# Twelve-pair weight ring: relocated scratch buffers, bias loads moved to the sync queue, and a reordered expert step

A Trainium2 kernel in raw Bass, reviewed for correctness before it was run.

## The reference

~~~python
import jax
import jax.numpy as jnp
from jax import lax
import numpy as np
D_MODEL = 1024
BATCH = 1
SEQ = 256
DEPTH = 1
RET_HEADS = 4
RET_DK = 64
RET_DV = 128
RET_CHUNK = 128
RET_THETA = 10000.0
MOBA_HEADS = 8
MOBA_DH = 64
MOBA_BLOCK = 256
MOBA_TOPK = 3
MOBA_Q_CHUNK = 16
ROPE_THETA = 500000.0
ROPE_DIM = MOBA_DH // 4
RET_QK_W = RET_HEADS * RET_DK
RET_V_W = RET_HEADS * RET_DV
MOBA_W = MOBA_HEADS * MOBA_DH
D_MIX = RET_V_W + MOBA_W
D_IN = 2 * RET_QK_W + 2 * RET_V_W + 3 * MOBA_W
SPLITS = [int(v) for v in np.cumsum([RET_QK_W, RET_QK_W, RET_V_W, RET_V_W, MOBA_W, MOBA_W])]
N_EXPERTS = 32
TOP_K = 4
D_EXPERT = D_MODEL
SWIGLU_LIMIT = 7.0
SWIGLU_ALPHA = 1.702
MOE_BLOCK = 256
RMS_EPS = 1e-5
GN_EPS = 1e-6
NEG_INF = -1e30
kernel_name = "hybrid_retention_moba_moe_layer"
def rms_norm(x, w):
    xf = x.astype(jnp.float32)
    y = xf * lax.rsqrt(jnp.mean(xf * xf, axis=-1, keepdims=True) + RMS_EPS)
    return (y * w.astype(jnp.float32)).astype(x.dtype)
def rotary(x, pos, rot_dim, theta):
    half = rot_dim // 2
    inv_freq = theta ** (-2.0 * jnp.arange(half, dtype=jnp.float32) / rot_dim)
    ang = pos.astype(jnp.float32)[:, None] * inv_freq[None, :]
    cos = jnp.cos(ang)[None, :, None, :]
    sin = jnp.sin(ang)[None, :, None, :]
    xf = x.astype(jnp.float32)
    x1 = xf[..., :half]
    x2 = xf[..., half:rot_dim]
    out = jnp.concatenate([x1 * cos - x2 * sin, x1 * sin + x2 * cos, xf[..., rot_dim:]], axis=-1)
    return out.astype(x.dtype)
def retention(q, k, v):
    b, s, h, dk = q.shape
    dv = v.shape[-1]
    c = RET_CHUNK
    nc = s // c
    to_chunks = lambda t: t.reshape(b, nc, c, h, t.shape[-1]).transpose(0, 3, 1, 2, 4).astype(jnp.float32)
    qc = to_chunks(q)
    kc = to_chunks(k) * (dk ** -0.5)
    vc = to_chunks(v)
    log_g = jnp.log1p(-jnp.exp2(-5.0 - jnp.arange(h, dtype=jnp.float32)))
    idx = jnp.arange(c, dtype=jnp.float32)
    rel = idx[:, None] - idx[None, :]
    decay = jnp.where(rel >= 0, jnp.exp(log_g[:, None, None] * jnp.maximum(rel, 0.0)), 0.0)
    scores = jnp.einsum("bhcnd,bhcmd->bhcnm", qc, kc) * decay[:, None]
    inner = jnp.einsum("bhcnm,bhcme->bhcne", scores, vc)
    zeta = jnp.exp(log_g[:, None] * (c - 1.0 - idx))
    chunk_state = jnp.einsum("bhcmd,bhcme->bhcde", kc * zeta[:, None, :, None], vc)
    chunk_decay = jnp.exp(log_g * c)[:, None, None]
    def step(r, u):
        return chunk_decay * r + u, r
    _, r_prev = lax.scan(step, jnp.zeros((b, h, dk, dv), jnp.float32), chunk_state.transpose(2, 0, 1, 3, 4))
    r_prev = r_prev.transpose(1, 2, 0, 3, 4)
    xi = jnp.exp(log_g[:, None] * (idx + 1.0))
    cross = jnp.einsum("bhcnd,bhcde->bhcne", qc * xi[:, None, :, None], r_prev)
    return (inner + cross).transpose(0, 2, 3, 1, 4).reshape(b, s, h, dv)
def moba_attention(q, k, v):
    b, h, s, d = q.shape
    nb = -(-s // MOBA_BLOCK)
    sp = nb * MOBA_BLOCK
    pad = [(0, 0), (0, 0), (0, sp - s), (0, 0)]
    q = jnp.pad(q, pad)
    k = jnp.pad(k, pad)
    v = jnp.pad(v, pad)
    kb = k.reshape(b, h, nb, MOBA_BLOCK, d)
    vb = v.reshape(b, h, nb, MOBA_BLOCK, d)
    k_mean = jnp.mean(kb.astype(jnp.float32), axis=3)
    gate = jnp.einsum("bhsd,bhnd->bhsn", q.astype(jnp.float32), k_mean)
    q_blk = jnp.arange(sp) // MOBA_BLOCK
    fully_past = jnp.arange(nb)[None, :] < q_blk[:, None]
    gate = jnp.where(fully_past, gate, NEG_INF)
    k_sel = max(1, min(MOBA_TOPK, nb - 1))
    _, sel = lax.top_k(gate, k_sel)
    nq = sp // MOBA_Q_CHUNK
    qs = q.reshape(b, h, nq, MOBA_Q_CHUNK, d).transpose(2, 0, 1, 3, 4)
    sels = sel.reshape(b, h, nq, MOBA_Q_CHUNK, k_sel).transpose(2, 0, 1, 3, 4)
    gather = jax.vmap(jax.vmap(lambda blocks, ids: blocks[ids]))
    scale = d ** -0.5
    key_in_blk = jnp.arange(MOBA_BLOCK)
    slot_ids = jnp.arange(k_sel)
    def query_chunk(args):
        ci, q_c, sel_c = args
        q0 = ci * MOBA_Q_CHUNK
        blk = q0 // MOBA_BLOCK
        k_own = lax.dynamic_index_in_dim(kb, blk, axis=2, keepdims=False)
        v_own = lax.dynamic_index_in_dim(vb, blk, axis=2, keepdims=False)
        k_g = gather(kb, sel_c)
        v_g = gather(vb, sel_c)
        s_own = jnp.einsum("bhqd,bhld->bhql", q_c, k_own, preferred_element_type=jnp.float32) * scale
        q_in_blk = q0 % MOBA_BLOCK + jnp.arange(MOBA_Q_CHUNK)
        s_own = jnp.where(key_in_blk[None, :] <= q_in_blk[:, None], s_own, NEG_INF)
        s_sel = jnp.einsum("bhqd,bhqkld->bhqkl", q_c, k_g, preferred_element_type=jnp.float32) * scale
        s_sel = jnp.where((slot_ids < blk)[:, None], s_sel, NEG_INF)
        n_sel = k_sel * MOBA_BLOCK
        logits = jnp.concatenate([s_sel.reshape(b, h, MOBA_Q_CHUNK, n_sel), s_own], axis=-1)
        p = jax.nn.softmax(logits, axis=-1)
        p_sel = p[..., :n_sel].reshape(b, h, MOBA_Q_CHUNK, k_sel, MOBA_BLOCK).astype(v.dtype)
        p_own = p[..., n_sel:].astype(v.dtype)
        return (jnp.einsum("bhqkl,bhqkld->bhqd", p_sel, v_g, preferred_element_type=jnp.float32)
                + jnp.einsum("bhql,bhld->bhqd", p_own, v_own, preferred_element_type=jnp.float32))
    out = lax.map(query_chunk, (jnp.arange(nq), qs, sels))
    return out.transpose(1, 2, 0, 3, 4).reshape(b, h, sp, d)[:, :, :s]
def clamped_swiglu(u):
    gate, lin = jnp.split(u, 2, axis=-1)
    gate = jnp.minimum(gate, SWIGLU_LIMIT)
    lin = jnp.clip(lin, -SWIGLU_LIMIT, SWIGLU_LIMIT)
    return gate * jax.nn.sigmoid(SWIGLU_ALPHA * gate) * (lin + 1.0)
def moe_ffn(h, w_router, b_router, w1, b1, w2, b2):
    n, d = h.shape
    logits = jnp.dot(h, w_router, preferred_element_type=jnp.float32) + b_router.astype(jnp.float32)
    top_logit, top_e = lax.top_k(logits, TOP_K)
    gate = jax.nn.softmax(top_logit, axis=-1)
    n_pairs = n * TOP_K
    e_flat = top_e.reshape(n_pairs)
    order = jnp.argsort(e_flat).astype(jnp.int32)
    e_sorted = e_flat[order]
    counts = jnp.bincount(e_flat, length=N_EXPERTS).astype(jnp.int32)
    padded = (counts + MOE_BLOCK - 1) // MOE_BLOCK * MOE_BLOCK
    start = jnp.cumsum(counts) - counts
    pad_end = jnp.cumsum(padded)
    pad_start = pad_end - padded
    dest = pad_start[e_sorted] + jnp.arange(n_pairs, dtype=jnp.int32) - start[e_sorted]
    n_blocks = -(-n_pairs // MOE_BLOCK) + N_EXPERTS
    slot_pair = jnp.full((n_blocks * MOE_BLOCK,), n_pairs, dtype=jnp.int32).at[dest].set(order)
    slot_tok = slot_pair // TOP_K
    slot_gate = jnp.concatenate([gate.reshape(n_pairs), jnp.zeros((1,), gate.dtype)])[slot_pair]
    block_expert = jnp.minimum(
        jnp.searchsorted(pad_end, jnp.arange(n_blocks, dtype=jnp.int32) * MOE_BLOCK, side="right"),
        N_EXPERTS - 1)
    h_pad = jnp.concatenate([h, jnp.zeros((1, d), h.dtype)], axis=0)
    def expert_block(acc, xs):
        tok, g, e = xs
        u = jnp.dot(h_pad[tok], w1[e], preferred_element_type=jnp.float32) + b1[e]
        y = jnp.dot(clamped_swiglu(u).astype(h.dtype), w2[e], preferred_element_type=jnp.float32) + b2[e]
        return acc.at[tok].add(y * g[:, None]), None
    acc, _ = lax.scan(expert_block, jnp.zeros((n + 1, d), jnp.float32),
                      (slot_tok.reshape(n_blocks, MOE_BLOCK), slot_gate.reshape(n_blocks, MOE_BLOCK), block_expert))
    return acc[:n].astype(h.dtype)
def setup_inputs(seed: int = 0) -> dict:
    key = jax.random.key(seed)
    ks = jax.random.split(key, 13)
    f32 = jnp.float32
    nrm = lambda k, shape, scale: jax.random.normal(k, shape, f32) * scale
    return {
        "x": nrm(ks[0], (BATCH, SEQ, D_MODEL), 1.0),
        "norm1_w": 1.0 + nrm(ks[1], (DEPTH, D_MODEL), 0.02),
        "w_in": nrm(ks[2], (DEPTH, D_MODEL, D_IN), D_MODEL ** -0.5),
        "ret_norm_w": 1.0 + nrm(ks[3], (DEPTH, RET_V_W), 0.02),
        "w_out": nrm(ks[4], (DEPTH, D_MIX, D_MODEL), D_MIX ** -0.5),
        "norm2_w": 1.0 + nrm(ks[5], (DEPTH, D_MODEL), 0.02),
        "w_router": nrm(ks[6], (DEPTH, D_MODEL, N_EXPERTS), D_MODEL ** -0.5),
        "b_router": nrm(ks[7], (DEPTH, N_EXPERTS), 0.01),
        "w1": nrm(ks[8], (DEPTH, N_EXPERTS, D_MODEL, 2 * D_EXPERT), D_MODEL ** -0.5),
        "b1": nrm(ks[9], (DEPTH, N_EXPERTS, 2 * D_EXPERT), 0.01),
        "w2": nrm(ks[10], (DEPTH, N_EXPERTS, D_EXPERT, D_MODEL), D_EXPERT ** -0.5),
        "b2": nrm(ks[11], (DEPTH, N_EXPERTS, D_MODEL), 0.01),
        "final_norm_w": 1.0 + nrm(ks[12], (D_MODEL,), 0.02),
    }
def reference(x, norm1_w, w_in, ret_norm_w, w_out, norm2_w, w_router, b_router, w1, b1, w2, b2, final_norm_w):
    b, s, d = x.shape
    pos = jnp.arange(s)
    for i in range(DEPTH):
        h = rms_norm(x, norm1_w[i])
        proj = jnp.dot(h, w_in[i])
        rq, rk, rv, rg, mq, mk, mv = jnp.split(proj, SPLITS, axis=-1)
        rq = rotary(rq.reshape(b, s, RET_HEADS, RET_DK), pos, RET_DK, RET_THETA)
        rk = rotary(rk.reshape(b, s, RET_HEADS, RET_DK), pos, RET_DK, RET_THETA)
        ret = retention(rq, rk, rv.reshape(b, s, RET_HEADS, RET_DV))
        mu = jnp.mean(ret, axis=-1, keepdims=True)
        var = jnp.mean(jnp.square(ret - mu), axis=-1, keepdims=True)
        ret = ((ret - mu) * lax.rsqrt(var + GN_EPS)).reshape(b, s, RET_V_W) * ret_norm_w[i].astype(jnp.float32)
        ret = (jax.nn.silu(rg.astype(jnp.float32)) * ret).astype(x.dtype)
        mq = rotary(mq.reshape(b, s, MOBA_HEADS, MOBA_DH), pos, ROPE_DIM, ROPE_THETA).transpose(0, 2, 1, 3)
        mk = rotary(mk.reshape(b, s, MOBA_HEADS, MOBA_DH), pos, ROPE_DIM, ROPE_THETA).transpose(0, 2, 1, 3)
        mv = mv.reshape(b, s, MOBA_HEADS, MOBA_DH).transpose(0, 2, 1, 3)
        moba = moba_attention(mq, mk, mv).transpose(0, 2, 1, 3).reshape(b, s, MOBA_W).astype(x.dtype)
        x = x + jnp.dot(jnp.concatenate([ret, moba], axis=-1), w_out[i])
        h2 = rms_norm(x, norm2_w[i]).reshape(b * s, d)
        x = x + moe_ffn(h2, w_router[i], b_router[i], w1[i], b1[i], w2[i], b2[i]).reshape(b, s, d)
    return rms_norm(x, final_norm_w)
_drawn_inputs = setup_inputs
def setup_inputs(seed=0):
    import zlib
    import numpy as np
    out = dict(_drawn_inputs(seed))
    spreads = {}
    factors = {'b1': 8.0, 'b2': 8.0, 'final_norm_w': 2.884}
    for name, (base, spread) in spreads.items():
        noise = np.random.default_rng([zlib.crc32(name.encode()), seed]).standard_normal(out[name].shape)
        drawn = base * np.exp(spread * noise) if base else spread * noise
        out[name] = jnp.asarray(drawn.astype(out[name].dtype))
    for name, factor in factors.items():
        out[name] = (out[name] * factor).astype(out[name].dtype)
    return out
~~~

## The kernel before

This version passed the check below.

Parts that the change does not touch are left out, as marked.

~~~python
import concourse.bass as bass
from concourse import mybir
from contextlib import ExitStack
F32 = mybir.dt.float32
BF16 = mybir.dt.bfloat16
I32 = mybir.dt.int32
ALU = mybir.AluOpType
ACT = mybir.ActivationFunctionType
AX = mybir.AxisListType
P = 128
SEQ = 256
T = SEQ // P
D = 1024
C = D // P
RET_HEADS, RET_DK, RET_DV = 4, 64, 128
MOBA_HEADS, MOBA_DH, MOBA_ROPE = 8, 64, 16
D_IN = 3072
E = 32
TOPK = 4
F = 1024
SLOTS = 64
ROUNDS = SEQ // SLOTS
BANK = 512
LIMIT, ALPHA = 7.0, 1.702
RMS_EPS, GN_EPS = 1e-5, 1e-6
SLOTS_1M = 22
SLOT_COLS = 2048
PAIRS = SLOTS_1M // 2
WIN_COLS = SLOT_COLS // C
WIN_CHUNKS = D_IN // WIN_COLS
WOUT_CHUNKS = C // 2
HEAD_CHUNKS = WIN_CHUNKS + WOUT_CHUNKS
W1_CHUNKS = C // 2
W2_CHUNKS = C // 4
STEP_CHUNKS = W1_CHUNKS + W2_CHUNKS
ROUND_CHUNKS = E * STEP_CHUNKS
PEEL = 9
UNROLL = 11
ITERS = (E - PEEL - 1) // UNROLL
TURNS = UNROLL * STEP_CHUNKS // PAIRS
LAST = E - 1
assert PEEL + ITERS * UNROLL + 1 == E and TURNS * PAIRS == UNROLL * STEP_CHUNKS
SENTINEL = 3.0e38
LT_BANK, LOGIT_BANK = (3, 0), (1, 4)
WARM_TOPK, WARM_PLACE = 24, 16
WARM_X, WARM_WIN = 32, 48
RQ, RK, RV, RG, MQ, MK, MV = 0, 256, 512, 1024, 1536, 2048, 2560
CHUNK_COL = [MQ, MK, MQ + 256, MK + 256, MV, MV + 256, RQ, RK, RV, RV + 256, RG, RG + 256]
FIRST_ORDER = [0, 1, 2, 3, 4, 5, 10, 6, 8, 7, 9]
WOUT_ORDER = [2, 3, 0, 1]
KEPT_PARTS = [("ident", P), ("slot", 2 * SLOTS), ("row", E)]
HEAD_PARTS = [("before", P), ("causal", P), ("decay", RET_HEADS * SEQ), ("ret_cos", T * RET_DK), ("ret_sin", T * RET_DK),
              ("moba_cos", T * MOBA_ROPE), ("moba_sin", T * MOBA_ROPE)]
KEPT_COLS = sum(n for _, n in KEPT_PARTS)
HEAD_COLS = sum(n for _, n in HEAD_PARTS)
LATE_PARTS = [("wr", C * E), ("logits", T * (E + TOPK)), ("marked", T * (E + TOPK)), ("expl", T * E), ("brb", E)]
def col(e):
    return slice(e, e + 1) if isinstance(e, int) else bass.ds(e, 1)
def half_cols(half):
    return slice(half * BANK, (half + 1) * BANK)
def local_expert(i, j):
    return i * UNROLL + j
def step_chunks(j):
    return W1_CHUNKS if j == 0 else W2_CHUNKS if j == E else STEP_CHUNKS
# ... lines 65 to 74 left out
def layer_kernel(nc, x, norm1_w, w_in, ret_norm_w, w_out, norm2_w, w_router, b_router,
# ... lines 76 to 83 left out
    with ctx:
        def sb(name, shape, dt=F32):
            return ctx.enter_context(nc.sbuf_tensor(name, shape, dt))
        def sem(name):
            return ctx.enter_context(nc.semaphore(name))
        ctx.enter_context(nc.allow_non_contiguous_dma(reason="norm weights, one element per partition and tile"))
        PS = ctx.enter_context(nc.psum_tensor("PS", [P, 8 * BANK], F32))
        def bank(b, n=1):
            return PS[:, b * BANK:(b + n) * BANK]
        ring = sb("ring", [P, SLOTS_1M, SLOT_COLS])
        cst = sb("cst", [P, KEPT_COLS])
        resid = sb("resid", [P, T, D])
        work = sb("work", [P, 12 * SEQ + 4 * 3 * P])
        nat_flat = ring[:, HEAD_CHUNKS:HEAD_CHUNKS + 3, :].rearrange("p s n -> p (s n)")
        nat = nat_flat.rearrange("p (t n) -> p t n", t=T)
        mixT = ring[:, HEAD_CHUNKS + 3, :].rearrange("p (c n) -> p c n", c=C)
        hT = ring[:, HEAD_CHUNKS + 4, :].rearrange("p (t c n) -> p t c n", t=T, c=C)
        head_cst = ring[:, HEAD_CHUNKS + 5, 0:HEAD_COLS]
        late = sb("late", [P, BANK])
        n1w = sb("n1w", [P, C])
        n2w = sb("n2w", [P, C])
        stat = sb("stat", [P, 64])
        gn_rstd = sb("gn_rstd", [P, T * RET_HEADS])
        top = sb("top", [P, T, 8])
        gates = sb("gates", [P, T, E])
        member = sb("member", [P, T, E], BF16)
        before_w = sb("before_w", [P, P], BF16)
        ones_w = sb("ones_w", [P, P], BF16)
# ... lines 112 to 132 left out
        bn = c_at["expl"][:, 0:T * RET_HEADS * 6].rearrange("p (g s) -> p g s", s=6)
        gn = c_at["expl"][:, T * RET_HEADS * 6:T * RET_HEADS * 8].rearrange("p (g s) -> p g s", s=2)
        resid_v = resid[:, :, :].rearrange("p t (q i s) -> p t q s i", q=C // 2, s=2)
        def x_cols(t, c):
            return resid_v[:, t, c // 2, c % 2, :]
        decay = c_at["decay"].rearrange("p (h n) -> p h n", h=RET_HEADS)
        slot_id = c_at["slot"]
        row_id = c_at["row"]
        ret_cos = c_at["ret_cos"].rearrange("p (t d) -> p t d", t=T)
        ret_sin = c_at["ret_sin"].rearrange("p (t d) -> p t d", t=T)
        moba_cos = c_at["moba_cos"].rearrange("p (t d) -> p t d", t=T)
        moba_sin = c_at["moba_sin"].rearrange("p (t d) -> p t d", t=T)
        qkT = work[:, 0:12 * SEQ].rearrange("p (i n) -> p i n", n=SEQ)
        prob = work[:, 3072:3840].rearrange("p (s n) -> p s n", s=2)
        probT = work[:, 3840:4608].rearrange("p (s n) -> p s n", s=2)
        decayed = prob
        retw = nat[:, 0, MQ:MQ + 512]
        ret = nat[:, :, RQ:RQ + 512]
        h2T = work[:, 0:2048].rearrange("p (t c n) -> p t c n", t=T, c=C)
        lT = work[:, 3072:3328].rearrange("p (t n) -> p t n", t=T)
        b1_sb = work[0:2 * E, 3328:4352]
        b2_sb = work[2 * E:3 * E, 3328:4352]
        dump = work[:, 2048:2048 + D]
        dump_end = work[:, 1280:1280 + D]
        fnw = ring[:, 2 * (ROUND_CHUNKS % PAIRS), 0:D]
        gh = work[:, 0:512].rearrange("p (c s) -> p c s", c=C)
        pick = work[:, 512:640].rearrange("p (t s) -> p t s", t=T)
        pickg = work[:, 640:896].rearrange("p (t s) -> p t s", t=T)
        putb = work[:, 896:1152]
        bsel = work[0:2 * E, 1152:1216]
        g_sb = work[:, 1280:1792]
        a_sb = work[:, 1792:2304]
        s_sb = work[:, 2304:2816]
        aT = work[:, 2816:3328].rearrange("p (c n) -> p c n", c=4)
        gx = late[:, :]
        y_sb = late[:, :]
        scr = sb("scr", [P, 256])
        gsig = nat[:, :, MK:MK + 512]
        gatesT = scr[2 * E:3 * E, 0:SEQ]
        head_full = [sem(f"head_full{s}") for s in range(HEAD_CHUNKS)]
        pair_full = [sem(f"pair_full{d}") for d in range(PAIRS)]
        chunk_used = sem("chunk_used")
        x_in = [sem(f"x_in{t}") for t in range(T)]
        cst_in = sem("cst_in")
        ident_in = sem("ident_in")
        n1w_in = sem("n1w_in")
        small_in = sem("small_in")
        fnw_in = sem("fnw_in")
        warm_w_ready = sem("warm_w_ready")
        warm = sem("warm")
        retw_in = sem("retw_in")
        late_in = sem("late_in")
        out_done = sem("out_done")
        sumsq_ready = sem("sumsq_ready")
        var_ready = sem("var_ready")
        std_ready = sem("std_ready")
        rstd_ready = sem("rstd_ready")
        xT_done = sem("xT_done")
        hT_ready = sem("hT_ready")
        nat_ready = sem("nat_ready")
        roped = sem("roped")
        qkT_done = sem("qkT_done")
        qkT_ready = sem("qkT_ready")
        score_done = sem("score_done")
# ... lines 197 to 268 left out
        def _(sp):
            for t in range(T):
                sp.dma_start(resid[:, t, :], x_v[:, t, :]).then_inc(x_in[t], 16)
            for j, col in enumerate(CHUNK_COL):
                dst = ring[:, j, :].rearrange("p (c n) -> p c n", c=C)
                sp.dma_start(dst, win_v[:, :, col:col + WIN_COLS]).then_inc(head_full[j], 16)
            for j, pair in enumerate(WOUT_ORDER):
                s = WIN_CHUNKS + j
                dst = ring[:, s, :].rearrange("p (c n) -> p c n", c=2)
                sp.dma_start(dst, wout_v[:, 2 * pair:2 * pair + 2, :]).then_inc(head_full[s], 16)
            def load(r, i, j, k):
                e, d = local_expert(i, j), pair_of(j, k)
                dst = ring[:, 2 * d:2 * d + 2, :].rearrange("p a n -> p (a n)")
                if j < E and k < W1_CHUNKS:
                    sp.dma_start(dst, w1_v[e, k, :, :]).then_inc(pair_full[d], 16)
                else:
                    sp.dma_start(dst, w2_v[e - 1, down_chunk(j, k), :, :]).then_inc(pair_full[d], 16)
            for g in FIRST_ORDER:
                if g == 10:
                    sp.wait_ge(decayed_ready, RET_HEADS)
                    sp.wait_ge(chunk_used, WIN_CHUNKS)
                elif g == 8:
                    sp.wait_ge(retT_done, 2)
                else:
                    sp.wait_ge(chunk_used, min(2 * g + 2, HEAD_CHUNKS))
                if g < W1_CHUNKS:
                    load(0, 0, 0, g)
                else:
                    load(0, 0, 1 + (g - W1_CHUNKS) // STEP_CHUNKS, (g - W1_CHUNKS) % STEP_CHUNKS)
            def step_loads(r, i, j):
                for k in range(step_chunks(j)):
                    g = place_in_stream(j, k)
                    if g < PAIRS:
                        if isinstance(r, int):
                            continue
                        sp.wait_ge(chunk_used, r * ROUND_CHUNKS + HEAD_CHUNKS)
                    else:
                        sp.wait_ge(chunk_used, r * ROUND_CHUNKS + i * (UNROLL * STEP_CHUNKS)
                                   + (HEAD_CHUNKS + g - PAIRS + 1))
                    load(r, i, j, k)
            run_experts(sp, step_loads, 0)
            sp.wait_ge(most_ready, 1)
            most_v = sp.value_load(most_i[0:1, 0:1], min_val=0, max_val=SEQ)
            with sp.If(most_v > SLOTS):
                with sp.Fori(1, ROUNDS) as r:
                    run_experts(sp, step_loads, r)
                sp.wait_ge(chunk_used, ROUNDS * ROUND_CHUNKS + HEAD_CHUNKS)
            sp.wait_ge(chunk_used, ROUND_CHUNKS + HEAD_CHUNKS - PAIRS + 1)
            sp.dma_start(fnw, final_norm_w.rearrange("(a n) -> a n", a=1).broadcast_to([P, D])).then_inc(fnw_in, 16)
            for k in range(2 * T):
                t, cols = k // 2, half_cols(k % 2)
                sp.wait_ge(out_ready, k + 1)
                sp.dma_start(out_v[:, t, cols], resid[:, t, cols]).then_inc(out_done, 16)
            sp.wait_ge(out_done, 16 * 2 * T)
        @block.gpsimd
        def _(pool):
            pool.wait_ge(qkT_done, 4)
            pool.dma_start(retw, ret_norm_w.broadcast_to([P, 512])).then_inc(retw_in, 16)
            pool.wait_ge(probT_ready, MOBA_HEADS)
            pool.wait_ge(pv_done, 4)
            pool.wait_ge(ret_done, RET_HEADS)
            for v in range(2):
                pool.dma_start(b1_sb[v * E:(v + 1) * E, :], b1[0, :, v * F:(v + 1) * F]).then_inc(late_in, 16)
            pool.dma_start(b2_sb, b2[0, :, :]).then_inc(late_in, 16)
            pool.wait_ge(late_in, 48)
        @block.scalar
        def _(act):
            act.dma_start(ident, consts[:, 0:P]).then_inc(ident_in, 16)
            act.dma_start(n1w[:, :], norm1_w.rearrange("l (c p) -> p (l c)", p=P)).then_inc(n1w_in, 16)
            act.dma_start(head_cst, consts[:, KEPT_COLS:]).then_inc(cst_in, 16)
            act.dma_start(cst[:, P:], consts[:, P:KEPT_COLS]).then_inc(small_in, 16)
            for q in range(C // 2):
                act.dma_start(n2w[:, 2 * q:2 * q + 2], norm2_w[0, 2 * q * P:2 * (q + 1) * P]
                              .rearrange("(p s) -> p s", s=2)).then_inc(small_in, 16)
            act.dma_start(brb, b_router.broadcast_to([P, E])).then_inc(small_in, 16)
            act.dma_start(wr.rearrange("p (q s) n -> p q (s n)", s=2),
                          w_router.rearrange("l (q p s) n -> p (l q) (s n)", p=P, s=2)).then_inc(small_in, 16)
            act.wait_ge(warm, 1)
            nc.scalar.activation(stat[:, 63:64], stat[:, 62:63], ACT.Sqrt)
            for t in range(T):
                act.wait_ge(x_in[t], 16)
                if t:
                    act.wait_ge(sumsq_ready, t)
                nc.scalar.activation(work[:, 0:D], resid[:, t, :], ACT.Square, scale=1.0 / 32.0,
                                     accum_out=stat[:, t:t + 1]).then_inc(sumsq_ready, 1)
            act.wait_ge(var_ready, 1)
            nc.scalar.activation(stat[:, 4:6], stat[:, 2:4], ACT.Sqrt).then_inc(std_ready, 1)
            def take_proj(j):
                act.wait_ge(chunk_used, j + 1)
                c0 = CHUNK_COL[j]
                for t in range(T):
                    ins = nc.scalar.activation(nat[:, t, c0:c0 + WIN_COLS],
                                               bank(4 + j % 2)[:, t * WIN_COLS:(t + 1) * WIN_COLS], ACT.Copy,
                                               scale=stat[:, 6 + t:7 + t])
                ins.then_inc(nat_ready, 1)
            def exps(g):
                for h in (2 * g, 2 * g + 1):
# ... lines 366 to 386 left out
            for t in range(T):
                nc.scalar.activation(gsig[:, t, :], nat[:, t, RG:RG + 512], ACT.Sigmoid).then_inc(siglu_ready, 1)
            act.wait_ge(gnvar_ready, 1)
            nc.scalar.activation(gn_rstd[:, :], gn_rstd[:, :], ACT.Sqrt).then_inc(gnstd_ready, 1)
# ... lines 391 to 395 left out
                                             ACT.Copy).then_inc(h2T0_ready, 1)
                act.wait_ge(x2_ready, t + 1)
                act.wait_ge(sumsq_ready, T + t)
                nc.scalar.activation(dump, resid[:, t, :], ACT.Square, scale=1.0 / 32.0,
                                     accum_out=stat[:, t:t + 1]).then_inc(sumsq_ready, 1)
                act.wait_ge(var_ready, 2 + t)
                nc.scalar.activation(stat[:, 4 + t:5 + t], stat[:, 2 + t:3 + t], ACT.Sqrt).then_inc(std_ready, 1)
            for t in range(T):
                act.wait_ge(top_ready, 1)
                nc.scalar.activation(expl[:, t, :], logits[:, t, 0:E], ACT.Exp,
                                     bias=stat[:, 20 + t:21 + t]).then_inc(topexp_ready, 1)
            def take_rows(n):
                act.wait_ge(rows_done, n)
                nc.scalar.activation(gx, bank(4), ACT.Copy).then_inc(rows_ready, 1)
            def expert_act(r, i, j):
                n = r * E + local_expert(i, j)
                if j < E:
                    act.wait_ge(gate_ready, n + 1)
                    nc.scalar.activation(s_sb, g_sb, ACT.Sigmoid, scale=ALPHA).then_inc(sig_ready, 1)
                if j < LAST:
                    take_rows(n + 1)
                if j > 0:
                    act.wait_ge(chunk_used, down_done(j, n))
                    nc.scalar.activation(y_sb, bank(5), ACT.Copy).then_inc(y_ready, 1)
                if j < E:
# ... lines 421 to 442 left out
        def _(dve):
            steps = [0]
            def link(ins):
                steps[0] += 1
                ins.then_inc(dve_step, 1)
                dve.wait_ge(dve_step, steps[0])
            nc.vector.memset(ones_w[:, :], 1.0).then_inc(warm_w_ready, 1)
# ... lines 450 to 454 left out
            for b in range(4):
                t, c0 = b // 2, 4 * (b % 2)
                dve.wait_ge(xT_done, b + 1)
                nc.vector.tensor_tensor(hT[:, t, c0:c0 + 4, :], bank(b).rearrange("p (c n) -> p c n", c=4),
                                        w_cols(n1w, c0), ALU.mult).then_inc(hT_ready, 1)
            dve.wait_ge(sumsq_ready, T)
            nc.vector.tensor_scalar(stat[:, 2:4], stat[:, 0:2], RMS_EPS, None, ALU.add).then_inc(var_ready, 1)
# ... lines 462 to 466 left out
            def rope(j):
# ... lines 468 to 475 left out
                for t in range(T):
# ... lines 477 to 485 left out
                    if t == 0:
                        link(ins)
                ins.then_inc(roped, 1)
            def take_qkT(i, tile):
                dve.wait_ge(qkT_done, i + 1)
                nc.vector.tensor_copy(qkT[:, tile:tile + 2, :],
                                      bank(6).rearrange("p (i n) -> p i n", i=2)).then_inc(qkT_ready, 1)
            def mask_max(g):
                for h in (2 * g, 2 * g + 1):
# ... lines 495 to 506 left out
                    nc.vector.tensor_scalar(stat[:, 8 + 2 * (h % 2):10 + 2 * (h % 2)], m, -MOBA_DH ** -0.5, None,
                                            ALU.mult).then_inc(negmax_ready, 1)
            def normalise(g):
                for h in (2 * g, 2 * g + 1):
# ... lines 511 to 516 left out
                    nc.vector.tensor_scalar(prob[:, h % 2, P:3 * P], prob[:, h % 2, P:3 * P], r[:, 1:2], None,
                                            ALU.mult).then_inc(prob_ready, 1)
            def take_probT(g):
                for h in (2 * g, 2 * g + 1):
                    dve.wait_ge(probT_done, h + 1)
                    nc.vector.tensor_copy(probT[:, h % 2, :], bank(2 if h % 2 == 0 else 7)[:, 0:3 * P]
                                          ).then_inc(probT_ready, 1)
            def take_pv(g):
                dve.wait_ge(pv_done, g + 1)
                nc.vector.tensor_copy(mixT[:, 4 + g, :], bank(3)[:, 0:SEQ]).then_inc(pv_taken, 1)
            rope(0)
            rope(1)
# ... lines 529 to 553 left out
            take_pv(3)
            for h in range(RET_HEADS):
                dve.wait_ge(rscore_done, h + 1)
                if h >= 2:
                    dve.wait_ge(ret_done, h - 1)
                s = bank(6 + h % 2)
                nc.vector.tensor_tensor(decayed[:, h % 2, 0:SEQ], s[:, 0:SEQ], decay[:, h, :], ALU.mult)
                nc.vector.tensor_tensor(decayed[:, h % 2, SEQ:SEQ + P], s[:, SEQ:SEQ + P], decay[:, h, 0:P],
                                        ALU.mult).then_inc(decayed_ready, 1)
            dve.wait_ge(retw_in, 16)
            dve.wait_ge(nat_ready, WIN_CHUNKS)
            dve.wait_ge(siglu_ready, T)
            for t in range(T):
                link(nc.vector.tensor_tensor(nat[:, t, RG:RG + 512], nat[:, t, RG:RG + 512], gsig[:, t, :], ALU.mult))
                link(nc.vector.tensor_tensor(nat[:, t, RG:RG + 512], nat[:, t, RG:RG + 512], retw, ALU.mult))
            dve.wait_ge(ret_done, RET_HEADS)
            for t in range(T):
                for h in range(RET_HEADS):
                    nc_in = bank(t)[:, h * RET_DV:(h + 1) * RET_DV]
                    ins = nc.vector.bn_stats(bn[:, t * RET_HEADS + h, :], nc_in)
            link(ins)
            for g in range(T * RET_HEADS):
                ins = nc.vector.bn_aggr(gn[:, g, :], bn[:, g, :])
            link(ins)
            nc.vector.tensor_scalar(gn_rstd[:, :], gn[:, :, 1], GN_EPS, None, ALU.add).then_inc(gnvar_ready, 1)
            dve.wait_ge(gnstd_ready, 1)
            link(nc.vector.reciprocal(gn_rstd[:, :], gn_rstd[:, :]))
            for t in range(T):
                for h in range(RET_HEADS):
# ... lines 583 to 587 left out
                nc.vector.tensor_tensor(ret[:, t, :], ret[:, t, :], nat[:, t, RG:RG + 512],
                                        ALU.mult).then_inc(ret_ready, 1)
            for i in range(2):
                dve.wait_ge(retT_done, i + 1)
# ... lines 592 to 594 left out
            nc.vector.tensor_tensor(wr, wr, n2w[:, :].unsqueeze(2).broadcast_to([P, C, E]),
                                    ALU.mult).then_inc(wr_ready, 1)
            def rms_var(t):
                dve.wait_ge(sumsq_ready, T + t + 1)
# ... lines 599 to 609 left out
            rms_reciprocal(0)
            dve.wait_ge(chunk_used, HEAD_CHUNKS)
            nc.vector.tensor_tensor(resid[:, 1, :], resid[:, 1, :], bank(6, 2), ALU.add).then_inc(x2_ready, 1)
            for b in range(2):
# ... lines 614 to 627 left out
            link(ins)
            nc.vector.tensor_scalar(stat[:, 20:22], top[:, :, 0], -1.0, None, ALU.mult).then_inc(top_ready, 1)
            dve.wait_ge(top_ready, 1)
            link(nc.vector.memset(top[:, :, TOPK:8], -SENTINEL))
# ... lines 632 to 641 left out
            def make_pick(e):
                for t in range(T):
                    ins = nc.vector.tensor_scalar(pick[:, t, :], slot_id[:, 0:SLOTS], place[:, t, col(e)],
                                                  stat[:, 6 + t:7 + t], ALU.is_equal, ALU.mult)
                ins.then_inc(pick_ready, 1)
            def make_pickg(e):
                for t in range(T):
                    ins = nc.vector.tensor_scalar(pickg[:, t, :], slot_id, place[:, t, col(e)], gates[:, t, col(e)],
                                                  ALU.is_equal, ALU.mult)
                ins.then_inc(pickg_ready, 1)
            def make_bsel(e):
                nc.vector.tensor_copy(bsel, row_id[0:2 * E, col(e)].broadcast_to([2 * E, SLOTS])
                                      ).then_inc(bsel_ready, 1)
            def take_gather(n):
                dve.wait_ge(gather_done, n)
                nc.vector.tensor_tensor(gh.rearrange("p (h c) s -> p h c s", h=2),
                                        bank(4).rearrange("p (c h s) -> p h c s", c=4, h=2),
                                        n2w[:, :].rearrange("p (h c) -> p h c", h=2).unsqueeze(3)
                                        .broadcast_to([P, 2, 4, SLOTS]), ALU.mult).then_inc(gh_ready, 1)
            def take_put(n):
                dve.wait_ge(put_done, n)
                nc.vector.tensor_copy(putb, bank(4)[:, 0:SEQ]).then_inc(put_ready, 1)
            def expert_dve(r, i, j):
                if j == E:
# ... lines 666 to 675 left out
                dve.wait_ge(chunk_used, up_done(j, n))
                nc.vector.tensor_scalar(g_sb, bank(0), LIMIT, None, ALU.min).then_inc(gate_ready, 1)
                nc.vector.tensor_scalar(a_sb, bank(1), LIMIT, -LIMIT, ALU.min, ALU.max).then_inc(lin_ready, 1)
                dve.wait_ge(gate_ready, n + 1)
                dve.wait_ge(lin_ready, n + 1)
                nc.vector.scalar_tensor_tensor(a_sb, a_sb, 1.0, g_sb, ALU.add, ALU.mult).then_inc(glin_ready, 1)
                dve.wait_ge(glin_ready, n + 1)
                dve.wait_ge(sig_ready, n + 1)
                nc.vector.tensor_tensor(a_sb, a_sb, s_sb, ALU.mult).then_inc(act_ready, 1)
                if j < LAST:
                    take_gather(n + 1)
# ... lines 687 to 708 left out
            dve.wait_ge(gatesT_done, 1)
            nc.vector.tensor_copy(gatesT, bank(7)[0:E, 0:SEQ]).then_inc(gatesT_ready, 1)
            run_experts(dve, expert_dve, 0)
            most_v = dve.value_load(most_i[0:1, 0:1], min_val=0, max_val=SEQ)
# ... lines 713 to 732 left out
            def final_norm(t, half):
                cols = half_cols(half)
                nc.vector.scalar_tensor_tensor(resid[:, t, cols], resid[:, t, cols], stat[:, 6 + t:7 + t],
                                               fnw[:, cols], ALU.mult, ALU.mult).then_inc(out_ready, 1)
            dve.wait_ge(pick_ready, E)
            for k in range(2 * T):
# ... lines 739 to 753 left out
        def _(pe):
# ... lines 755 to 781 left out
            def transpose_qk(i, j, nr):
# ... lines 783 to 785 left out
                for a in range(2):
                    for t in range(T):
                        last = nc.tensor.transpose(bank(6)[:, a * SEQ + t * P:a * SEQ + (t + 1) * P],
                                                   nat[:, t, CHUNK_COL[j] + a * P:CHUNK_COL[j] + (a + 1) * P], ident)
                last.then_inc(qkT_done, 1)
            def scores(g):
                pair = (2 * g, 2 * g + 1)
# ... lines 793 to 798 left out
                for h in pair:
                    q, k = qkT[rows[h % 2], 4 + h // 2, :], qkT[rows[h % 2], 8 + h // 2, :]
                    mm(bank(h % 2)[:, P:3 * P], q[:, P:SEQ], k, start=True, stop=True).then_inc(score_done, 1)
            def transpose_prob(g):
                for h in (2 * g, 2 * g + 1):
# ... lines 804 to 808 left out
            def prob_v(g):
                pe.wait_ge(nat_ready, 6)
                if g:
                    pe.wait_ge(pv_taken, g)
                pe.wait_ge(probT_ready, 2 * g + 2)
                for a, b, key, block, first, end in ((0, P, 0, 0, True, True), (P, SEQ, 0, 1, True, False),
                                                     (P, SEQ, 1, 2, False, True)):
                    for h in (2 * g, 2 * g + 1):
                        v = nat[:, key, MV + h * MOBA_DH:MV + (h + 1) * MOBA_DH]
                        last = mm(bank(3)[64 * (h % 2):64 * (h % 2) + 64, a:b], v,
                                  probT[:, h % 2, block * P:(block + 1) * P], start=first, stop=end)
                last.then_inc(pv_done, 1)
            def ret_scores(g):
                if g:
# ... lines 823 to 826 left out
                for h in (2 * g, 2 * g + 1):
                    r = slice(64 * (h % 2), 64 * (h % 2) + 64)
                    mm(bank(6 + h % 2)[:, SEQ:SEQ + P], qkT[r, 2 + h // 2, P:SEQ], qkT[r, h // 2, P:SEQ],
                       start=True, stop=True).then_inc(rscore_done, 1)
            def ret_v(h):
                pe.wait_ge(decayed_ready, h + 1)
# ... lines 833 to 836 left out
                mm(bank(1)[:, cols], decayed[:, h % 2, 2 * P:3 * P], v[:, 1, :], start=False,
                   stop=True).then_inc(ret_done, 1)
            project(0)
            project(1)
# ... lines 841 to 868 left out
            pe.wait_ge(qkT_ready, 6)
            pe.wait_ge(probT_ready, MOBA_HEADS)
            ret_scores(0)
            project(11)
            pe.wait_ge(masked, MOBA_HEADS)
            ret_v(0)
            ret_v(1)
# ... lines 876 to 930 left out
            for t in range(T):
                pe.wait_ge(lT_ready, t + 1)
                mm(bank(LOGIT_BANK[t])[:, 0:E], lT[:, t, :], row_id, start=True, stop=True).then_inc(logits_done, 1)
            keep_warm(WARM_TOPK)
            pe.wait_ge(member_ready, 1)
# ... lines 936 to 938 left out
            mm(bank(2)[:, 2 * E:3 * E], ones_w[:, :], member[:, 0, :], start=True, stop=False)
            mm(bank(2)[:, 2 * E:3 * E], ones_w[:, :], member[:, 1, :], start=False, stop=True).then_inc(prefix_done, 1)
            keep_warm(WARM_PLACE)
            def put_transposes(n):
# ... lines 943 to 957 left out
            def bias(n):
                pe.wait_ge(bsel_ready, n + 1)
                for v in range(2):
                    for half in range(2):
                        last = mm(bank(v)[64 * half:64 * half + 64, :], bsel[v * E:(v + 1) * E, :],
                                  b1_sb[v * E:(v + 1) * E, half * BANK:(half + 1) * BANK], start=True, stop=False)
                last.then_inc(bias_done, 1)
            def turn_rows(n):
                pe.wait_ge(rows_ready, n)
                gx_v = gx.rearrange("p (q i s) -> p q s i", q=2, s=2)
                for c in range(4):
                    last = nc.tensor.transpose(bank(4)[:, c * P:(c + 1) * P], gx_v[:, c // 2, c % 2, :], ident)
                last.then_inc(gather_done, 1)
            def combine(n):
                for t in range(T):
                    for half in range(2):
                        rows = slice(64 * half, 64 * half + 64)
                        last = mm(bank(2 + 4 * t + half), putb[rows, t * P:(t + 1) * P], y_sb[rows, :],
                                  start=False, stop=False, skip_group_check=True)
                        last.then_inc(combined, 1)
            def up(r, i, j, first):
                for q in range(W1_CHUNKS):
                    d = pair_of(j, q)
                    pe.wait_ge(pair_full[d], pair_count(r, i, j, q))
                    if first and q == W1_CHUNKS // 2:
                        pe.wait_ge(gh_ready, 1)
                        transpose_gates()
                    for c in (2 * q, 2 * q + 1):
                        for v in range(2):
                            for half in range(2):
                                last = mm(bank(v)[64 * half:64 * half + 64, :], gh[:, c, :],
                                          ring[:, 2 * d + c % 2, v * F + half * BANK:v * F + (half + 1) * BANK],
                                          start=False, stop=(c == C - 1))
                    last.then_inc(chunk_used, 1)
# ... lines 992 to 1002 left out
            def expert_pe(r, i, j):
                n = r * E + local_expert(i, j)
                first = isinstance(r, int) and j == 0
                if j == E:
# ... lines 1007 to 1011 left out
                    return
                if first:
                    pe.wait_ge(gh0_ready, 1)
                else:
                    pe.wait_ge(gh_ready, n + 1)
                up(r, i, j, first)
                if j > 0:
                    pe.wait_ge(put_ready, n)
                if j < LAST:
                    gather_rows(n + 1)
                    pe.wait_ge(lin_ready, n + 1)
                    bias(n + 1)
                    turn_rows(n + 1)
                if first:
                    start_accumulators()
                if j > 0:
                    pe.wait_ge(actT_ready, n)
                    down(r, i, j)
                pe.wait_ge(act_ready, n + 1)
                if j > 0:
                    pe.wait_ge(y_ready, n)
                a_v = a_sb.rearrange("p (i s) -> p s i", s=4)
                for c in range(4):
                    last = nc.tensor.transpose(bank(5)[:, c * P:(c + 1) * P], a_v[:, c, :], ident)
                last.then_inc(actT_done, 1)
                if j > 0:
                    combine(n)
                if j < LAST:
                    pe.wait_ge(gh_ready, n + 2)
                put_transposes(n + 1)
            def transpose_gates():
                pe.wait_ge(most_ready, 1)
                for t in range(T):
                    last = nc.tensor.transpose(bank(7)[0:E, t * P:(t + 1) * P], gates[:, t, 0:E], ident)
                last.then_inc(gatesT_done, 1)
            def start_accumulators():
                pe.wait_ge(gatesT_ready, 1)
                for t in range(T):
                    for half in range(2):
                        mm(bank(2 + 4 * t + half), gatesT[:, t * P:(t + 1) * P], b2_sb[:, half * BANK:(half + 1) * BANK],
                           start=True, stop=False, skip_group_check=True)
            pe.wait_ge(pick_ready, 1)
            for half in range(2):
                for c in range(4):
                    last = gather_tile(bank(4 + half)[:, c * SLOTS:(c + 1) * SLOTS], 4 * half + c)
                last.then_inc(gather0_done, 1)
            pe.wait_ge(late_in, 48)
            bias(0)
            run_experts(pe, expert_pe, 0)
            most_v = pe.value_load(most_i[0:1, 0:1], min_val=0, max_val=SEQ)
            with pe.If(most_v > SLOTS):
                with pe.Fori(1, ROUNDS) as r:
                    pe.wait_ge(put_ready, r * E)
# ... lines 1065 to 1069 left out
def constants():
# ... lines 1071 to 1081 left out
    part["slot"] = np.tile(np.arange(SLOTS), (P, 2))
    part["row"] = p[:, None] % E == np.arange(E)[None, :]
    for name, dim, theta in (("ret", RET_DK, 10000.0), ("moba", MOBA_ROPE, 500000.0)):
        half = dim // 2
        inv = f(theta) ** (f(-2.0) * np.arange(half, dtype=f) / f(dim))
        ang = np.arange(SEQ, dtype=f)[:, None] * inv[None, :].astype(f)
        cos, sin = np.cos(ang), np.sin(ang)
        for which, tab in (("cos", np.concatenate([cos, cos], 1)), ("sin", np.concatenate([-sin, sin], 1))):
            part[f"{name}_{which}"] = tab.reshape(T, P, dim).transpose(1, 0, 2).reshape(P, -1)
    return np.concatenate([part[n].astype(f) for n, _ in KEPT_PARTS + HEAD_PARTS], axis=1)
_INS = ["x", "norm1_w", "w_in", "ret_norm_w", "w_out", "norm2_w", "w_router", "b_router",
        "w1", "b1", "w2", "b2", "final_norm_w"]
def kernel(**inputs):
    import numpy as np
    import concourse.bacc as bacc
    from concourse.bass_utils import run_bass_kernel_spmd
    nc = bacc.Bacc("TRN2", target_bir_lowering=False, num_devices=1)
    arrays, args = {}, []
    for name, a in [(n, inputs[n]) for n in _INS] + [("consts", constants())]:
        a = np.ascontiguousarray(a)
        arrays[f"in_{name}"] = a
        args.append(nc.dram_tensor(f"in_{name}", a.shape, mybir.dt.from_np(a.dtype), kind="ExternalInput").ap())
    args.append(nc.dram_tensor("out_0", (1, SEQ, D), F32, kind="ExternalOutput").ap())
    layer_kernel(nc, *args)
    r = run_bass_kernel_spmd(nc, [arrays], core_ids=[0])
    return r.results[0]["out_0"]
~~~

## The change

The change deepens the weight ring from 22 to 24 slots, so twelve 2 MiB pair loads can be in flight instead of eleven. Space comes from a smaller software-DMA scratch, now that no DMA is issued from GpSimd, and from a shorter `work` buffer, with `probT` and `retw` living in the new ring slots during the head. In the expert loop the gathered rows are staged in `g_sb`, and their transposes follow the down projection, so the copy out of PSUM hides behind matmuls. The first combine now opens the accumulators, and the down bias is added a few steps later.

~~~diff
--- before.py
+++ after.py
@@ -22,9 +22,9 @@
 ROUNDS = SEQ // SLOTS
 BANK = 512
 LIMIT, ALPHA = 7.0, 1.702
 RMS_EPS, GN_EPS = 1e-5, 1e-6
-SLOTS_1M = 22
+SLOTS_1M = 24
 SLOT_COLS = 2048
 PAIRS = SLOTS_1M // 2
 WIN_COLS = SLOT_COLS // C
 WIN_CHUNKS = D_IN // WIN_COLS
@@ -33,21 +33,23 @@
 W1_CHUNKS = C // 2
 W2_CHUNKS = C // 4
 STEP_CHUNKS = W1_CHUNKS + W2_CHUNKS
 ROUND_CHUNKS = E * STEP_CHUNKS
-PEEL = 9
-UNROLL = 11
+PEEL = 7
+UNROLL = 12
 ITERS = (E - PEEL - 1) // UNROLL
 TURNS = UNROLL * STEP_CHUNKS // PAIRS
 LAST = E - 1
+BIAS_STEP = 3
 assert PEEL + ITERS * UNROLL + 1 == E and TURNS * PAIRS == UNROLL * STEP_CHUNKS
 SENTINEL = 3.0e38
 LT_BANK, LOGIT_BANK = (3, 0), (1, 4)
 WARM_TOPK, WARM_PLACE = 24, 16
 WARM_X, WARM_WIN = 32, 48
+DGE_SCRATCH = 1024
 RQ, RK, RV, RG, MQ, MK, MV = 0, 256, 512, 1024, 1536, 2048, 2560
 CHUNK_COL = [MQ, MK, MQ + 256, MK + 256, MV, MV + 256, RQ, RK, RV, RV + 256, RG, RG + 256]
-FIRST_ORDER = [0, 1, 2, 3, 4, 5, 10, 6, 8, 7, 9]
+FIRST_ORDER = [0, 1, 2, 3, 4, 5, 10, 11, 6, 8, 7, 9]
 WOUT_ORDER = [2, 3, 0, 1]
 KEPT_PARTS = [("ident", P), ("slot", 2 * SLOTS), ("row", E)]
 HEAD_PARTS = [("before", P), ("causal", P), ("decay", RET_HEADS * SEQ), ("ret_cos", T * RET_DK), ("ret_sin", T * RET_DK),
               ("moba_cos", T * MOBA_ROPE), ("moba_sin", T * MOBA_ROPE)]
@@ -92,9 +94,9 @@
             return PS[:, b * BANK:(b + n) * BANK]
         ring = sb("ring", [P, SLOTS_1M, SLOT_COLS])
         cst = sb("cst", [P, KEPT_COLS])
         resid = sb("resid", [P, T, D])
-        work = sb("work", [P, 12 * SEQ + 4 * 3 * P])
+        work = sb("work", [P, 12 * SEQ + 5 * SEQ])
         nat_flat = ring[:, HEAD_CHUNKS:HEAD_CHUNKS + 3, :].rearrange("p s n -> p (s n)")
         nat = nat_flat.rearrange("p (t n) -> p t n", t=T)
         mixT = ring[:, HEAD_CHUNKS + 3, :].rearrange("p (c n) -> p c n", c=C)
         hT = ring[:, HEAD_CHUNKS + 4, :].rearrange("p (t c n) -> p t c n", t=T, c=C)
@@ -143,11 +145,11 @@
         moba_cos = c_at["moba_cos"].rearrange("p (t d) -> p t d", t=T)
         moba_sin = c_at["moba_sin"].rearrange("p (t d) -> p t d", t=T)
         qkT = work[:, 0:12 * SEQ].rearrange("p (i n) -> p i n", n=SEQ)
         prob = work[:, 3072:3840].rearrange("p (s n) -> p s n", s=2)
-        probT = work[:, 3840:4608].rearrange("p (s n) -> p s n", s=2)
+        probT = ring[:, HEAD_CHUNKS + 6, 0:768].rearrange("p (s n) -> p s n", s=2)
         decayed = prob
-        retw = nat[:, 0, MQ:MQ + 512]
+        retw = ring[:, HEAD_CHUNKS + 6, 768:1280]
         ret = nat[:, :, RQ:RQ + 512]
         h2T = work[:, 0:2048].rearrange("p (t c n) -> p t c n", t=T, c=C)
         lT = work[:, 3072:3328].rearrange("p (t n) -> p t n", t=T)
         b1_sb = work[0:2 * E, 3328:4352]
@@ -163,9 +165,9 @@
         g_sb = work[:, 1280:1792]
         a_sb = work[:, 1792:2304]
         s_sb = work[:, 2304:2816]
         aT = work[:, 2816:3328].rearrange("p (c n) -> p c n", c=4)
-        gx = late[:, :]
+        gx = g_sb
         y_sb = late[:, :]
         scr = sb("scr", [P, 256])
         gsig = nat[:, :, MK:MK + 512]
         gatesT = scr[2 * E:3 * E, 0:SEQ]
@@ -180,8 +182,9 @@
         fnw_in = sem("fnw_in")
         warm_w_ready = sem("warm_w_ready")
         warm = sem("warm")
         retw_in = sem("retw_in")
+        gated = sem("gated")
         late_in = sem("late_in")
         out_done = sem("out_done")
         sumsq_ready = sem("sumsq_ready")
         var_ready = sem("var_ready")
@@ -286,8 +289,16 @@
             for g in FIRST_ORDER:
                 if g == 10:
                     sp.wait_ge(decayed_ready, RET_HEADS)
                     sp.wait_ge(chunk_used, WIN_CHUNKS)
+                elif g == 11:
+                    sp.wait_ge(probT_ready, MOBA_HEADS)
+                    sp.wait_ge(pv_done, 4)
+                    sp.wait_ge(ret_done, RET_HEADS)
+                    for v in range(2):
+                        sp.dma_start(b1_sb[v * E:(v + 1) * E, :], b1[0, :, v * F:(v + 1) * F]).then_inc(late_in, 16)
+                    sp.dma_start(b2_sb, b2[0, :, :]).then_inc(late_in, 16)
+                    sp.wait_ge(gated, T)
                 elif g == 8:
                     sp.wait_ge(retT_done, 2)
                 else:
                     sp.wait_ge(chunk_used, min(2 * g + 2, HEAD_CHUNKS))
@@ -319,19 +330,8 @@
                 t, cols = k // 2, half_cols(k % 2)
                 sp.wait_ge(out_ready, k + 1)
                 sp.dma_start(out_v[:, t, cols], resid[:, t, cols]).then_inc(out_done, 16)
             sp.wait_ge(out_done, 16 * 2 * T)
-        @block.gpsimd
-        def _(pool):
-            pool.wait_ge(qkT_done, 4)
-            pool.dma_start(retw, ret_norm_w.broadcast_to([P, 512])).then_inc(retw_in, 16)
-            pool.wait_ge(probT_ready, MOBA_HEADS)
-            pool.wait_ge(pv_done, 4)
-            pool.wait_ge(ret_done, RET_HEADS)
-            for v in range(2):
-                pool.dma_start(b1_sb[v * E:(v + 1) * E, :], b1[0, :, v * F:(v + 1) * F]).then_inc(late_in, 16)
-            pool.dma_start(b2_sb, b2[0, :, :]).then_inc(late_in, 16)
-            pool.wait_ge(late_in, 48)
         @block.scalar
         def _(act):
             act.dma_start(ident, consts[:, 0:P]).then_inc(ident_in, 16)
             act.dma_start(n1w[:, :], norm1_w.rearrange("l (c p) -> p (l c)", p=P)).then_inc(n1w_in, 16)
@@ -339,8 +339,9 @@
             act.dma_start(cst[:, P:], consts[:, P:KEPT_COLS]).then_inc(small_in, 16)
             for q in range(C // 2):
                 act.dma_start(n2w[:, 2 * q:2 * q + 2], norm2_w[0, 2 * q * P:2 * (q + 1) * P]
                               .rearrange("(p s) -> p s", s=2)).then_inc(small_in, 16)
+            act.dma_start(retw, ret_norm_w.broadcast_to([P, 512])).then_inc(retw_in, 16)
             act.dma_start(brb, b_router.broadcast_to([P, E])).then_inc(small_in, 16)
             act.dma_start(wr.rearrange("p (q s) n -> p q (s n)", s=2),
                           w_router.rearrange("l (q p s) n -> p (l q) (s n)", p=P, s=2)).then_inc(small_in, 16)
             act.wait_ge(warm, 1)
@@ -404,8 +405,10 @@
                 act.wait_ge(top_ready, 1)
                 nc.scalar.activation(expl[:, t, :], logits[:, t, 0:E], ACT.Exp,
                                      bias=stat[:, 20 + t:21 + t]).then_inc(topexp_ready, 1)
             def take_rows(n):
+                act.wait_ge(sig_ready, n)
+                act.wait_ge(glin_ready, n)
                 act.wait_ge(rows_done, n)
                 nc.scalar.activation(gx, bank(4), ACT.Copy).then_inc(rows_ready, 1)
             def expert_act(r, i, j):
                 n = r * E + local_expert(i, j)
@@ -564,9 +567,11 @@
             dve.wait_ge(nat_ready, WIN_CHUNKS)
             dve.wait_ge(siglu_ready, T)
             for t in range(T):
                 link(nc.vector.tensor_tensor(nat[:, t, RG:RG + 512], nat[:, t, RG:RG + 512], gsig[:, t, :], ALU.mult))
-                link(nc.vector.tensor_tensor(nat[:, t, RG:RG + 512], nat[:, t, RG:RG + 512], retw, ALU.mult))
+                ins = nc.vector.tensor_tensor(nat[:, t, RG:RG + 512], nat[:, t, RG:RG + 512], retw, ALU.mult)
+                ins.then_inc(gated, 1)
+            dve.wait_ge(gated, T)
             dve.wait_ge(ret_done, RET_HEADS)
             for t in range(T):
                 for h in range(RET_HEADS):
                     nc_in = bank(t)[:, h * RET_DV:(h + 1) * RET_DV]
@@ -967,14 +972,14 @@
                 gx_v = gx.rearrange("p (q i s) -> p q s i", q=2, s=2)
                 for c in range(4):
                     last = nc.tensor.transpose(bank(4)[:, c * P:(c + 1) * P], gx_v[:, c // 2, c % 2, :], ident)
                 last.then_inc(gather_done, 1)
-            def combine(n):
+            def combine(n, start=False):
                 for t in range(T):
                     for half in range(2):
                         rows = slice(64 * half, 64 * half + 64)
                         last = mm(bank(2 + 4 * t + half), putb[rows, t * P:(t + 1) * P], y_sb[rows, :],
-                                  start=False, stop=False, skip_group_check=True)
+                                  start=start, stop=False, skip_group_check=True)
                         last.then_inc(combined, 1)
             def up(r, i, j, first):
                 for q in range(W1_CHUNKS):
                     d = pair_of(j, q)
@@ -1020,37 +1025,40 @@
                 if j < LAST:
                     gather_rows(n + 1)
                     pe.wait_ge(lin_ready, n + 1)
                     bias(n + 1)
-                    turn_rows(n + 1)
-                if first:
-                    start_accumulators()
                 if j > 0:
                     pe.wait_ge(actT_ready, n)
                     down(r, i, j)
+                if j < LAST:
+                    turn_rows(n + 1)
                 pe.wait_ge(act_ready, n + 1)
                 if j > 0:
                     pe.wait_ge(y_ready, n)
                 a_v = a_sb.rearrange("p (i s) -> p s i", s=4)
                 for c in range(4):
                     last = nc.tensor.transpose(bank(5)[:, c * P:(c + 1) * P], a_v[:, c, :], ident)
                 last.then_inc(actT_done, 1)
                 if j > 0:
-                    combine(n)
+                    if isinstance(r, int) and j == 1:
+                        pe.wait_ge(gatesT_ready, 1)
+                    combine(n, isinstance(r, int) and j == 1)
+                if isinstance(r, int) and j == BIAS_STEP:
+                    add_down_bias()
                 if j < LAST:
                     pe.wait_ge(gh_ready, n + 2)
                 put_transposes(n + 1)
             def transpose_gates():
                 pe.wait_ge(most_ready, 1)
                 for t in range(T):
                     last = nc.tensor.transpose(bank(7)[0:E, t * P:(t + 1) * P], gates[:, t, 0:E], ident)
                 last.then_inc(gatesT_done, 1)
-            def start_accumulators():
+            def add_down_bias():
                 pe.wait_ge(gatesT_ready, 1)
                 for t in range(T):
                     for half in range(2):
                         mm(bank(2 + 4 * t + half), gatesT[:, t * P:(t + 1) * P], b2_sb[:, half * BANK:(half + 1) * BANK],
-                           start=True, stop=False, skip_group_check=True)
+                           start=False, stop=False, skip_group_check=True)
             pe.wait_ge(pick_ready, 1)
             for half in range(2):
                 for c in range(4):
                     last = gather_tile(bank(4 + half)[:, c * SLOTS:(c + 1) * SLOTS], 4 * half + c)
@@ -1094,9 +1102,9 @@
 def kernel(**inputs):
     import numpy as np
     import concourse.bacc as bacc
     from concourse.bass_utils import run_bass_kernel_spmd
-    nc = bacc.Bacc("TRN2", target_bir_lowering=False, num_devices=1)
+    nc = bacc.Bacc("TRN2", target_bir_lowering=False, num_devices=1, dynamic_dma_scratch_size=DGE_SCRATCH)
     arrays, args = {}, []
     for name, a in [(n, inputs[n]) for n in _INS] + [("consts", constants())]:
         a = np.ascontiguousarray(a)
         arrays[f"in_{name}"] = a
~~~

## The check

The check is the build for the chip, then a run in the instruction-level simulator with its race detector on. The run must end, and the outputs must be finite and agree with the reference within bounds. The ways it can end:

A. it passes
B. a data race: two accesses to the same memory (SBUF, PSUM or DRAM) that nothing orders, a PSUM bank conflict among them
C. a semaphore race: a wait that different increments can meet, or an increment or clear that is not ordered with a wait and can change what the wait sees
D. deadlock or hang: instructions wait on each other for ever, whether the build finds the cycle, the simulator stops, or the run times out
E. NaN or inf turns up in an output or on the way
F. wrong values: finite, but they differ from the reference by more than the check allows
G. a read of memory that was never written or still holds another tile's data, or an access out of bounds
H. the build refuses the kernel: no space, an operand or instruction that the hardware rules do not allow, or a check of the builder such as low-precision accumulation
I. the chip stops the program with an error

## The review, before the run

**Space.** The ring grows by 2 × 8192 B per partition, `work` shrinks by 256 fp32 (1024 B), and the scratch falls from 16 KiB to 1024 B. The net growth of 15360 B equals the space freed, so the slack is what it was before. `b1_sb` ends at column 4352, exactly the new width of `work`. The GpSimd DMAs are gone. What cannot be seen is whether the builder accepts a 1024-byte scratch.

**Ring arithmetic.** `STEP_CHUNKS` is 6, so 12·6 = 72 = 6·12, and 7 + 2·12 + 1 = 32; both asserts hold. A round has 192 chunks, exactly 16 per pair. `FIRST_ORDER` names 0 to 11 once each, and g = 10 and 11 map to step 2, k = 0 and 1. `fnw` becomes slot 0. Its last chunk is g = 180, and the wait is 192 + 16 − 12 + 1 = 197, which is that chunk's use. `pair_count` is hidden, but an even split is its easiest case.

**Slot 22 (pair 11).**
- `probT` is written by DVE and last read by `prob_v`. SP waits `pv_done` 4 before reloading.
- `retw` is written by an early ACT DMA, and DVE waits `retw_in`. Its last read increments `gated`, and SP waits `gated` at T.
- Slot 23 is idle in the head.
- Nothing leading to `gated` needs an expert weight or `late_in`, so SP cannot block itself here.

**Bias loads.** SP takes over the same three waits the pool had. Columns 3328 to 3840 are `prob`/`decayed`, closed by `ret_done`; 3840 to 4352 is now unused in the head. PE waits `late_in` only at the total of 48.

**DVE gating.** The second multiply trades `link` for `gated`. DVE still waits `gated` at T before continuing, and `link` keeps its own count.

**`gx = g_sb`, the riskiest alias.**
- ACT's write in step n follows the sigmoid's read (`sig_ready` n+1) and the DVE read (`glin_ready` n+1); both are waited in `take_rows(n + 1)`.
- PE reads after `rows_ready`.
- DVE's next `g_sb` write follows `take_gather(n + 1)`, which waits `gather_done`, incremented by the last transpose.
- At a round start, n = r·E is met by E increments per round.

`y_sb` now has `late` to itself. Its rewrite waits for the next down, which PE issues after the previous combine.

**Step order and deadlock.** `down` needs `actT_ready` n, from activations transposed in the previous step. `turn_rows` needs ACT's `take_rows`, which needs `glin_ready` and `rows_done`; neither depends on the down. ACT queues `take_rows` before its wait for the down, so both finish. While PE writes bank 5, ACT reads bank 4; then the banks swap. `put_transposes` still waits `gh_ready` n+2 before it reuses bank 4.

**Accumulators.** Banks 2, 3, 6 and 7 each receive one full [128, 512] matmul with start at round 0, step 1. `transpose_gates` left data in bank 7; the wait on `gatesT_ready` closes DVE's read of it. By the Trainium skill's PSUM page, that start sets the bits, so later matmuls without start accumulate. `add_down_bias` runs once, because step 3 lies inside the peel of 7 and r must be an int. No visible code overwrites `gatesT` or `b2_sb` before then. `combined` counts do not change. Only the fp32 summation order moves, so the numerics are safe.

**Least trust.** The small DMA scratch deserves the least, since only the builder decides it. Next is the longer life of `gatesT` inside `scr`, whose other users are hidden.

Chances: A 84%, B 5%, C 1%, D 2%, E 1%, F 2%, G 1%, H 4%, I 0%.

Forecast: A

## The result

The version passed the check. It also gave the right result on a Trainium2 chip.

## An earlier try

An earlier version of this change failed with a data race:

~~~text
RaceCondition: Single-core race (core 0)
WRITE(work) without proper synchronization with prior op READ(work) which is Activation instruction #67, but this WRITE is only synchronized with Activation instructions through #66.
Prior Instruction I-1713 : ACT Activation wait:S[gate_ready]>=1 out=[dt.float32@work_set+2304:[[4352, 128], [1, 512]]] in=[dt.float32@work_set+1280:[[4352, 128], [1, 512]], 0, 1.702, 0] func=ActivationFunctionType.Sigmoid  update:S[sig_ready]++1
Current Instruction I-1716 : ACT Activation wait:S[rows_done]>=1 out=[dt.float32@work_set+1280:[[4352, 128], [1, 512]]] in=[dt.float32@PS_set+2048:[[4096, 128], [1, 512]], 0, 1, 0] func=ActivationFunctionType.Copy  update:S[rows_ready]++1
~~~

From that version to this one:

~~~diff
--- before.py
+++ after.py
@@ -400,18 +400,19 @@
                 nc.scalar.activation(dump, resid[:, t, :], ACT.Square, scale=1.0 / 32.0,
                                      accum_out=stat[:, t:t + 1]).then_inc(sumsq_ready, 1)
                 act.wait_ge(var_ready, 2 + t)
                 nc.scalar.activation(stat[:, 4 + t:5 + t], stat[:, 2 + t:3 + t], ACT.Sqrt).then_inc(std_ready, 1)
             for t in range(T):
                 act.wait_ge(top_ready, 1)
                 nc.scalar.activation(expl[:, t, :], logits[:, t, 0:E], ACT.Exp,
                                      bias=stat[:, 20 + t:21 + t]).then_inc(topexp_ready, 1)
             def take_rows(n):
+                act.wait_ge(sig_ready, n)
                 act.wait_ge(glin_ready, n)
                 act.wait_ge(rows_done, n)
                 nc.scalar.activation(gx, bank(4), ACT.Copy).then_inc(rows_ready, 1)
             def expert_act(r, i, j):
                 n = r * E + local_expert(i, j)
                 if j < E:
                     act.wait_ge(gate_ready, n + 1)
                     nc.scalar.activation(s_sb, g_sb, ACT.Sigmoid, scale=ALPHA).then_inc(sig_ready, 1)
                 if j < LAST:
~~~

## Which parts matter

Each of these was run through the same check:

- the change without its part at lines 1038 to 1098 (from `combine(n)`) of the kernel before: was refused by the build ("AssertionError: ran out of SBUF while allocating tensor work (dt.float32[128, 4352]); need 17408B, have 6880B (base=222464, top=229344) /   line 1109, in kernel: layer_kernel(nc, *args) /   line 98, in layer_kernel: work = sb("work", [P, 12 * SEQ + 5 * SEQ])")

## Why

**Space.** The left-out run decides this. Without the part that holds `dynamic_dma_scratch_size=DGE_SCRATCH`, the build stopped at `work` with "need 17408B, have 6880B (base=222464, top=229344)", which is 10528 bytes short. At that base, `ring` (196608), `cst` (1152) and `resid` (8192) account for 205952 bytes. The other 16512 fit a 16 KiB reserve plus 128. Cutting the reserve to 1024 returns 15360 bytes, which is the two new slots (16384) less the 1024 bytes `work` gave up. That part also held the `combine` and bias edits, but the refusal came before any instruction was checked, so it says nothing about them.

**`gx = g_sb`.** The earlier try decides this. The sigmoid at `gate_ready` 1 reads `g_sb` at column 1280, and the copy at `rows_done` 1 overwrites it. Both run on ScalarE in expert 0's step, n = 0. The earlier version already waited on `glin_ready`, which orders DVE's read but not ScalarE's own. The detector did not accept program order and reported the write synchronized only through Activation #66, while the sigmoid is #67.

`act.wait_ge(sig_ready, n)` closes it. `take_rows(n + 1)` waits for n + 1, and each expert adds one. The buffer's next cycle is closed by `dve.wait_ge(gather_done, n)`, which DVE passes before its next `g_sb` write. Dropping `glin_ready` would expose DVE's read in the same way (not run).

**Slot 22.** `probT` and `retw` lie where pair 11 loads. SP waits for `pv_done` 4 and for `sp.wait_ge(gated, T)`, and DVE's last `retw` read carries the `gated` increment. Waiting for `chunk_used` at `WIN_CHUNKS` alone would not cover `retw` (not run).

**Bias destination.** `b1_sb` and `b2_sb` start at column 3328, inside `prob`/`decayed`. SP keeps the pool's waits on `probT_ready`, `pv_done` and `ret_done`. PE waits for all three loads with `pe.wait_ge(late_in, 48)`.

**Accumulators.** `combine(n, isinstance(r, int) and j == 1)` starts each of banks 2, 3, 6 and 7 once, over [128, 512]. By the Trainium skill's PSUM page, such a start clears the bank's bits and overwrites, and later matmuls without it add. So the bias must come after the start. At `BIAS_STEP = 3` it does, inside the peel of 7. A bias placed before the start would be lost (not run). `pe.wait_ge(gatesT_ready, 1)` keeps the start on bank 7 behind DVE's read of the transposed gates.

**Ring counts.** 72 chunks per unrolled iteration are 6 × 12, and 192 per round are 16 per pair. `fnw` uses slot 0, last held by chunk 180. Its use brings `chunk_used` to 16 + 181 = 197, and the wait is 192 + 16 − 12 + 1 = 197. One less would let the norm weights land on live weights (not run).

**Order on PE.** `down` precedes `turn_rows`. `turn_rows` waits for `rows_ready`. ScalarE queues that copy before its wait for the down projection, so there is no cycle.

**Not settled.** Only the SBUF cut and the `sig_ready` wait have failing runs behind them; the rest is reading plus one pass. No run shown says whether the branch `most_v > SLOTS` was taken. Several lines, `run_experts` among them, are left out.

## On a chip

The version gave the right result on a Trainium2 chip, so the one run is settled there. Whether the chip itself needs the `sig_ready` wait, where a read and a later write sit on one engine, rests on nothing shown; only the race detector demanded it.

## The review in hindsight

The forecast was right. The step that decided it is "ACT's write in step n follows the sigmoid's read (`sig_ready` n+1) and the DVE read (`glin_ready` n+1); both are waited in `take_rows(n + 1)`". It named `g_sb` the riskiest alias and found a separate wait for each of its two readers. The earlier try failed exactly where one of those waits was missing.

The space count was also right. The left-out run fits a reserve of about 16 KiB below `work` and shows a refusal when it is not cut. Naming the small scratch as the least trusted place was fair, since only the builder could show that 1024 bytes is accepted.

One thing could have been said more sharply: the sigmoid and the copy are on the same engine, so the wait looks redundant. The review listed it without saying why program order on ScalarE would not do for this check.

## What to carry to other kernels

When a staging buffer is moved onto a live tile, list every reader of the old contents, those on the writing engine included, and find a wait for each. In the earlier try here, a wait on DVE's reader alone left ScalarE's own read exposed, and the race detector refused it. When a ring is deepened, add up the bytes per partition with the DMA scratch included; here the build refused the larger ring with that reserve uncut. When an accumulator's opening matmul moves, check that it covers the bank once and comes before every other term, since a start clears the bits and overwrites.
